# A change to a kernel

A Trainium2 kernel in Tile. Each change is traced through the code before it is run; then its result is given, and at the end why.

## The inputs

From the reference program:

~~~python
D_MODEL = 2048
BATCH = 1
SEQ = 256
DEPTH = 2
DEC_BATCH = 8
DEC_SEQ = 4
PAST_LEN = 2048
PAGE_SIZE = 128
N_MIXERS = 2
N_CONV_LAYERS = (DEPTH + 1) // 2
N_SSM_LAYERS = DEPTH // 2
N_META = 16
D_CONV = D_MODEL
CONV_WIDTH = 3
SSM_GROUP_WIDTH = 16
SSM_GROUPS = D_MODEL // SSM_GROUP_WIDTH
SSM_STATE = 64
D_FF = 4 * D_MODEL
NORM_EPS = 1e-6
kernel_name = "hybrid_shortconv_s5_decoder_step"
~~~

The reference program's inputs, by name, type and shape:

~~~text
x_prompt: float32 [1, 256, 2048]
x_sample: float32 [8, 4, 2048]
state_conv: float32 [1, 8, 2, 2048]
state_ssm_re: float32 [1, 8, 128, 64]
state_ssm_im: float32 [1, 8, 128, 64]
meta_tokens: float32 [16, 2048]
norm_mixer: float32 [2, 2048]
norm_mlp: float32 [2, 2048]
norm_final: float32 [2048]
conv_w_in: float32 [1, 2048, 6144]
conv_w: float32 [1, 3, 2048]
conv_w_out: float32 [1, 2048, 2048]
ssm_lambda_re: float32 [1, 128, 64]
ssm_lambda_im: float32 [1, 128, 64]
ssm_log_step: float32 [1, 128]
ssm_b_re: float32 [1, 128, 64, 16]
ssm_b_im: float32 [1, 128, 64, 16]
ssm_c_re: float32 [1, 128, 16, 64]
ssm_c_im: float32 [1, 128, 16, 64]
ssm_d: float32 [1, 2048]
ssm_glu_w_a: float32 [1, 2048, 2048]
ssm_glu_w_b: float32 [1, 2048, 2048]
mlp_w_up: float32 [2, 2048, 8192]
mlp_w_down: float32 [2, 8192, 2048]
~~~

## The kernel

This version passes the check below. Parts that the changes do not touch are left out, as marked.

~~~python
import math
from contextlib import ExitStack
import concourse.bass as bass
import concourse.tile as tile
from concourse import mybir
from concourse.masks import make_identity
F32 = mybir.dt.float32
F32R = mybir.dt.float32r
I32 = mybir.dt.int32
AF = mybir.ActivationFunctionType
ALU = mybir.AluOpType
PSUM = bass.MemoryType.PSUM
DRAM = bass.MemoryType.DRAM
P = 128
D = 2048
DFF = 8192
NT = D // P
NK = 76
NP = 68
NS = 8
NM = 4
NL = NK - NM
N0 = 4 * NK
N1 = 4 * NL
EPS = 1e-6
LOOK = 2
NRAW = 4
BGOFF = 14
ULAG = 2
WP = 15
EARLY = [(("b", 0), 2), (("a", 0), 2), (("b", 1), 2), (("a", 1), 4), (("b", 2), 6), (("a", 2), 8), (("b", 3), 12)]
LATE = EARLY + [(("a", 3), 0)]
PERSTEP = ((0, 0), (0, 0), (0, 1), (1, 1), (1, 1), (1, 1), (0, 1), (1, 1), (1, 1), (1, 1), (1, 1), (1, 0), (0, 1),
           (1, 1), (1, 1), (1, 0))
class WeightStream:
    def __init__(self, nc, pool, slots):
        self.nc, self.pool, self.slots = nc, pool, slots
        self.raw, self.split = {}, {}
        self.idx = 0
        self.ndma = 0
        self.nprep = 0
        self.limit = len(slots)
    def dma_to(self, n):
        while self.ndma < min(n, self.limit):
            r = self.pool.tile([P, 2, 512], F32, tag="raw", name="raw", bufs=NRAW)
            self.nc.sync.dma_start(out=r, in_=self.slots[self.ndma][0])
            self.raw[self.ndma] = r
            self.ndma += 1
    def prep_to(self, n):
        while self.nprep < min(n, self.limit):
            i = self.nprep
            self.dma_to(i + 1)
            r = self.raw.pop(i)
            hi = self.pool.tile([P, 2, 512], F32R, tag="whi", name="whi", bufs=3)
            lo = self.pool.tile([P, 2, 512], F32R, tag="wlo", name="wlo", bufs=3)
            self.nc.scalar.activation(out=hi, in_=r, func=AF.Copy)
            eng = self.nc.gpsimd if self.slots[i][1] == "pool" else self.nc.vector
            eng.tensor_tensor(out=lo, in0=r, in1=hi.bitcast(F32), op=ALU.subtract)
            self.split[i] = (hi, lo)
            self.nprep += 1
    def take(self):
        i = self.idx
        self.prep_to(i + LOOK + 1)
        self.dma_to(i + LOOK + 1 + NRAW)
        self.idx += 1
        return self.split.pop(i)
def build(ctx, tc, I, O, dbg=None):
    nc = tc.nc
    V, S, G, T = nc.vector, nc.scalar, nc.gpsimd, nc.tensor
    cp = ctx.enter_context(tc.tile_pool(name="cp", bufs=1))
    wp = ctx.enter_context(tc.tile_pool(name="wp", bufs=1))
    rp = ctx.enter_context(tc.tile_pool(name="rp", bufs=1))
    tp = ctx.enter_context(tc.tile_pool(name="tp", bufs=2))
    pp = ctx.enter_context(tc.tile_pool(name="pp", bufs=1, space=PSUM))
    dp = ctx.enter_context(tc.tile_pool(name="dp", bufs=1, space=DRAM))
    ctx.enter_context(tc.manual_schedule())
    banks = pp.tile([P, 4096], F32, name="banks")
    turn = [0]
    def psum():
        turn[0] += 1
        i = (turn[0] - 1) % 7
        return banks[:, i * 512:(i + 1) * 512]
    def psum1():
        return banks[:, 3584:4096]
    slots = []
    def wslot(w, k0, c0, eng="dve"):
        slots.append((w[k0 * P:(k0 + 2) * P, c0:c0 + 512].rearrange("(t p) c -> p t c", p=P), eng))
    def wgroup(w, kts, c0, eng="dve"):
        for k0 in range(kts[0], kts[-1] + 1, 2):
            wslot(w, k0, c0, eng)
    KALL = list(range(NT))
    def wmlp(l):
        up, down = I["mlp_w_up"][l], I["mlp_w_down"][l]
        for f in range(9):
            if f < 8:
                for mg in range(2):
                    wgroup(up, KALL, f * 1024 + mg * 512)
            if f > 0:
                for mg in range(4):
                    wgroup(down, list(range((f - 1) * 8, f * 8)), mg * 512)
    w_in = I["conv_w_in"][0]
    for mg in range(4):
        for off in (D, 2 * D, 0):
            wgroup(w_in, KALL, off + mg * 512)
    for mg in range(4):
        wgroup(I["conv_w_out"][0], KALL, mg * 512)
    wmlp(0)
    gname = {"a": "ssm_glu_w_a", "b": "ssm_glu_w_b"}
    for (n, mg), c in EARLY:
        wgroup(I[gname[n]][0], KALL[:c], mg * 512)
    for (n, mg), c in LATE:
        wgroup(I[gname[n]][0], KALL[c:], mg * 512)
    wmlp(1)
    W = WeightStream(nc, wp, slots)
    tasks = []
    bg = []
    heavy = [True]
    def later(fn, delay=1, front=False):
        if front:
            i = 0
            while i < len(tasks) and tasks[i][2]:
                i += 1
            tasks.insert(i, (W.idx + delay, fn, True))
        else:
            tasks.append((W.idx + delay, fn, False))
    pend = []
    def run_pend():
        p = pend[:]
        pend.clear()
        for f in reversed(p):
            f()
    def pop_tasks(n):
        run_pend()
        if tasks and tasks[0][2] and tasks[0][0] <= W.idx:
            tasks.pop(0)[1]()
            if heavy[0]:
                return
        k = 0
        i = 0
        while i < len(tasks) and k < n:
            if not tasks[i][2] and tasks[i][0] <= W.idx:
                tasks.pop(i)[1]()
                k += 1
            else:
                i += 1
    def flush():
        while tasks or pend:
            run_pend()
            if tasks:
                tasks.pop(0)[1]()
    def slot_order(si, last):
        if last:
            return [(m, kk) for m in range(4) for kk in range(2)]
        order = [(m, kk) for kk in range(2) for m in range(4 if si else 3)]
        if si == 0:
            order += [(3, 0), (3, 1)]
        return order
    def products(ps, kts, rhs, n):
        def mm(m, kk, si, hi, lo):
            xh, xl = rhs(kts[si + kk])
            o = ps[m][:, :n]
            wh, wl = hi[:, kk, m * P:(m + 1) * P], lo[:, kk, m * P:(m + 1) * P]
            T.matmul(out=o, lhsT=wh, rhs=xh, start=si == 0 and kk == 0, stop=False)
            T.matmul(out=o, lhsT=wh, rhs=xl, start=False, stop=False)
            T.matmul(out=o, lhsT=wl, rhs=xh, start=False, stop=si + 2 >= len(kts) and kk == 1)
        return mm
    def group(kts, rhs, n, rate=1, fast=False):
        ps = [psum() for _ in range(4)]
        mm = products(ps, kts, rhs, n)
        for si in range(0, len(kts), 2):
            while si == 0 and len(tasks) > 3 and tasks[3][2]:
                tasks.pop(0)[1]()
            run_pend()
            hi, lo = W.take()
            order = slot_order(si, si + 2 >= len(kts))
            for m, kk in order[:4]:
                mm(m, kk, si, hi, lo)
            pop_tasks(rate)
            for m, kk in order[4:]:
                mm(m, kk, si, hi, lo)
            if len(tasks) > 5 or fast:
                pop_tasks(rate)
            else:
                run_pend()
            if bg:
                f = bg[0]
                if hasattr(f, "__next__"):
                    if next(f, bg) is bg:
                        bg.pop(0)
                else:
                    bg.pop(0)
                    if f is not None:
                        it = f()
                        if hasattr(it, "__next__") and next(it, bg) is not bg:
                            bg.insert(0, it)
        return ps
    ident = cp.tile([P, P], F32, name="ident")
    ones = cp.tile([P, P], F32, name="ones")
    pv = cp.tile([P, P], F32, name="pv")
    a4 = cp.tile([P, 5, 64], F32, name="a4")
    h = cp.tile([P, NT, N0], F32, name="h")
    acc = cp.tile([P, N0], F32, name="acc")
    rstd = cp.tile([P, N0], F32, name="rstd")
    rstd2 = cp.tile([P, N0], F32, name="rstd2")
    one1 = cp.tile([P, 1], F32, name="one1")
    MIX, MLP, FIN, CONV = 0, 32, 64, 80
    def pcol(base, t):
        return pv[:, base + t:base + t + 1]
    V.memset(one1, 1.0)
    V.memset(ones, 1.0)
    make_identity(nc, ident)
    G.memset(acc, 0.0)
    def warm_pe(n):
        ps = psum1()
        for _ in range(n):
            T.matmul(out=ps[:, :P], lhsT=ones, rhs=ones, start=True, stop=True)
    warm_pe(4)
    wc = tp.tile([P, 1], F32, tag="warm", name="wc")
    S.activation(out=wc, in_=one1, func=AF.Sqrt)
    xin = rp.tile([P, 2 * 8 * N0], F32, tag="HID", name="xin", bufs=2)
    xin2 = rp.tile([P, 2 * 8 * N0], F32, tag="HID", name="xin2", bufs=2)
    xc = [xin[:, 0:4096].rearrange("p (j c) -> p j c", j=4), xin2[:, 0:4096].rearrange("p (j c) -> p j c", j=4)]
    big = rp.tile([P, 12000], F32, tag="BIG", name="big")
    vyr = rp.tile([P, 2304], F32, tag="VYR", name="vyr")
    past = big[:, 6400:6656].rearrange("p (t r) -> p t r", t=NT)
    ncv = big[:, 6656:6944].rearrange("p (t r) -> p t r", t=NT)
    meta = I["meta_tokens"].rearrange("(k j) d -> k j d", j=4)
    xpr = I["x_prompt"][0].rearrange("(k j) d -> k j d", j=4)
# ... lines 229 to 231 left out
    def load_xp(c, n):
        nc.sync.dma_start(out=xc[c // 1024][NM:NP, :, c % 1024:c % 1024 + n], in_=xpr[:, :, c:c + n])
# ... lines 234 to 256 left out
    def cols(ap, n):
        v = ap.rearrange("p (j k) -> p j k", j=4)
        return v[:, :, v.shape[2] - n // 4:]
    def square_acc(t, n, eng=None, first=None, tag="sq", late=False):
# ... lines 261 to 264 left out
        if eng is None:
            sq = tp.tile([P, N0], F32, tag=tag, name="sq")
# ... lines 267 to 269 left out
        def add():
            (eng if eng is not None and t < 10 else V).tensor_tensor(out=acc[:, :n], in0=acc[:, :n], in1=sq[:, :n], op=ALU.add)
        if late:
            pend.append(lambda: pend.append(add))
        elif eng is None:
            pend.append(add)
        else:
            add()
    def scale_hi(x, t, n, base):
        S.activation(out=cols(x[:, 0, t, :n], n), in_=cols(h[:, t, :], n), func=AF.Copy, scale=pcol(base, t))
    def scale_lo(x, t, n, base):
        V.scalar_tensor_tensor(out=cols(x[:, 1, t, :n], n), in0=cols(h[:, t, :], n), scalar=pcol(base, t),
                               in1=cols(x[:, 0, t, :n], n).bitcast(F32), op0=ALU.mult, op1=ALU.subtract)
    def norm_tile(x, t, n, base, eng=None):
        square_acc(t, n, eng)
        scale_hi(x, t, n, base)
        pend.append(lambda: scale_lo(x, t, n, base))
    def rsqrt_from(ps, s, y, out, then=None):
        V.tensor_scalar(out=s, in0=ps, scalar1=1.0 / D, scalar2=EPS, op0=ALU.mult, op1=ALU.add)
        S.activation(out=out, in_=s, func=AF.Sqrt)
        def rest():
            V.reciprocal(out=y, in_=out)
            V.tensor_tensor(out=out, in0=y, in1=y, op=ALU.mult)
            V.scalar_tensor_tensor(out=out, in0=out, scalar=-0.5, in1=s, op0=ALU.mult, op1=ALU.mult)
            V.scalar_tensor_tensor(out=out, in0=out, scalar=1.5, in1=y, op0=ALU.add, op1=ALU.mult)
            if then is not None:
                then()
        pend.append(rest)
    def make_rstd(n, then=None):
        ps = psum1()
        T.matmul(out=ps[:, :n], lhsT=ones, rhs=acc[:, :n], start=True, stop=True)
        s = tp.tile([P, N0], F32, tag="sq", name="ns")
        y = tp.tile([P, N0], F32, tag="sq", name="ny")
        rsqrt_from(ps[:, :n], s[:, :n], y[:, :n], rstd[:, :n], then)
    xs = rp.tile([P, 2, NT, N0], F32R, tag="XS", name="xs")
    def params():
        ps = psum1()
        T.transpose(out=ps[:, :32], in_=prow[:32], identity=ident[:32, :32])
        V.tensor_copy(out=pv[:, :32], in_=ps[:, :32])
    def params2():
        ps = psum1()
        T.transpose(out=ps[:, :96], in_=prow2[:96], identity=ident[:96, :96])
        pend.append(lambda: V.tensor_copy(out=pv[:, 32:], in_=ps[:, :96]))
    def load_x(t, ps):
        for j in range(4):
            T.transpose(out=ps[:, j * NK:(j + 1) * NK],
                        in_=xc[t // 8][:NK, j, (t % 8) * P:(t % 8 + 1) * P], identity=ident[:NK, :NK])
        return ps
    def load_cp(t, ps):
        V.tensor_copy(out=h[:, t, :], in_=ps[:, :N0])
        scale_hi(xs, t, N0, MIX)
    def load_tile(t):
        ps = load_x(t, psum1())
        def cp():
            load_cp(t, ps)
            pend.append(lambda: scale_lo(xs, t, N0, MIX))
        pend.append(cp)
    p8 = [load_x(0, psum())]
    params()
    load_cp(0, p8[0])
    for t in range(1, 4):
        p8.append(load_x(t, psum()))
        load_cp(t, p8[t])
        if t == 1:
# ... lines 334 to 337 left out
    for t in range(4, 8):
        p8.append(load_x(t, psum()))
    W.prep_to(3)
    load_cp(4, p8[4])
    def lo_of(*ts):
        pend.append(lambda: [scale_lo(xs, t, N0, MIX) for t in ts])
    def squares(t, n):
        for u in range(t, t + n):
            square_acc(u, N0, G, False)
# ... lines 347 to 352 left out
    def load_past():
        ps = psum1()
        for t in range(NT):
            T.transpose(out=ps[:, t * 16:(t + 1) * 16], in_=scv[:, t * P:(t + 1) * P], identity=ident[:16, :16])
        pend.append(lambda: V.tensor_copy(out=past, in_=ps[:, :256].rearrange("p (t r) -> p t r", t=NT)))
    def rstd_conv():
        make_rstd(N0, lambda: V.tensor_tensor(out=rstd2, in0=rstd, in1=rstd, op=ALU.mult))
    d_b = dp.tile([2, 64, P, 16], F32, name="d_b")
    d_c = dp.tile([2, 64, P, 80], F32, name="d_c")
    d_m1 = dp.tile([NT, 2, 64, 4, 2, 64], F32, name="d_m1")
    d_m2 = dp.tile([NT, 2, 64, 4, 2, 64], F32, name="d_m2")
    d_u = dp.tile([D, N0], F32, name="d_u")
    d_rot = dp.tile([NT, P, 12 * NP], F32, name="d_rot")
    d_t = dp.tile([4, 16, P, 16, 4], F32, name="d_t")
    def prep_tasks():
        L = []
# ... lines 369 to 371 left out
        MAGIC = 12582912.0
        TWO_PI_A, TWO_PI_B = 6.28125, 1.9340515136718750e-3
        TWO_PI_C = 2 * math.pi - TWO_PI_A - TWO_PI_B
        EXPC = [1.0 / math.factorial(k) for k in range(9)]
        def nat(i, n=64):
            return st["vy"][:, i * 64:i * 64 + n]
        def t_alloc():
            st["vy"] = rp.tile([P, 2304], F32, tag="VYR", name="nat")
            st["big"] = rp.tile([P, 12000], F32, tag="BIG", name="prep")
            bg_ = st["big"]
            G.dma_start(out=nat(0), in_=I["ssm_lambda_re"][0])
            G.dma_start(out=nat(1), in_=I["ssm_lambda_im"][0])
            G.dma_start(out=nat(2, 1), in_=I["ssm_log_step"].rearrange("o g -> g o"))
            G.dma_start(out=nat(30, 16), in_=I["ssm_d"][0].rearrange("(g c) -> g c", c=16))
            G.dma_start(out=nat(31, 16), in_=I["norm_mixer"][1].rearrange("(g c) -> g c", c=16))
            G.dma_start(out=bg_[:, 0:1024], in_=I["ssm_b_re"][0].rearrange("g p c -> g (p c)"))
            G.dma_start(out=bg_[:, 1024:2048], in_=I["ssm_b_im"][0].rearrange("g p c -> g (p c)"))
        L.append(t_alloc)
        L += [None] * 3
        def vexp(x, out, ta, tb, tcc):
# ... lines 392 to 405 left out
        def t_exp():
            yield from vexp(nat(2, 1), nat(3, 1), nat(4, 1), nat(5, 1), nat(6, 1))
            yield
            V.tensor_scalar(out=nat(7), in0=nat(0), scalar1=nat(3, 1), scalar2=None, op0=ALU.mult)
            yield from vexp(nat(7), nat(24), nat(4), nat(5), nat(6))
# ... lines 411 to 425 left out
        def cmul(o, a, b):
            t = nat(4)
            V.tensor_tensor(out=nat(o), in0=nat(a), in1=nat(b), op=ALU.mult)
            V.tensor_tensor(out=t, in0=nat(a + 1), in1=nat(b + 1), op=ALU.mult)
            V.tensor_tensor(out=nat(o), in0=nat(o), in1=t, op=ALU.subtract)
            V.tensor_tensor(out=nat(o + 1), in0=nat(a), in1=nat(b + 1), op=ALU.mult)
            V.tensor_tensor(out=t, in0=nat(a + 1), in1=nat(b), op=ALU.mult)
            V.tensor_tensor(out=nat(o + 1), in0=nat(o + 1), in1=t, op=ALU.add)
# ... lines 434 to 453 left out
        def t_wnorm():
            for o, n in ((st["big"][:, 0:1024], 64), (st["big"][:, 1024:2048], 64), (nat(30, 16), 1)):
                v = o.rearrange("g (p c) -> g p c", c=16)
                V.tensor_tensor(out=v, in0=v, in1=nat(31, 16).unsqueeze(1).to_broadcast([P, n, 16]), op=ALU.mult)
                if n > 1:
                    yield
        def t_pow():
            for o, a, b in ((10, 8, 8), (12, 10, 8), (14, 10, 10), (18, 16, 8), (20, 18, 8), (22, 20, 8)):
                cmul(o, a, b)
                if o != 22:
                    yield
        def t_a4():
            ps = psum1()
            for ri in range(2):
                T.transpose(out=ps[:64, ri * P:(ri + 1) * P], in_=nat(14 + ri), identity=ident)
            V.memset(nat(28, P), 0.0)
            for x in range(4):
                T.matmul(out=ps[32 * x:32 * x + 16, 256:256 + P], lhsT=nat(30, 16), rhs=ident, start=True, stop=True)
            yield
            for x in range(4):
                sl = slice(32 * x, 32 * x + 16)
                V.tensor_copy(out=nat(28, 32)[sl].rearrange("r (c s) -> r c s", s=4),
                              in_=ps[sl, 256:256 + P].rearrange("r (c x s) -> r c x s", x=4, s=4)[:, :, x, :])
                V.tensor_copy(out=nat(29, 16)[sl], in_=ident[sl, sl])
            yield
            for g2 in range(2):
                sl = slice(g2 * 64, g2 * 64 + 64)
                re = ps[:64, 0:P].rearrange("p (q g) -> p q g", g=2)[:, :, g2]
                im = ps[:64, P:2 * P].rearrange("p (q g) -> p q g", g=2)[:, :, g2]
                V.tensor_copy(out=a4[sl, 0, :], in_=re)
                V.tensor_copy(out=a4[sl, 1, :], in_=im)
        def t_unit():
            def unit(o, c, s_):
                V.tensor_tensor(out=nat(5), in0=nat(c), in1=nat(c), op=ALU.mult)
                V.tensor_tensor(out=nat(6), in0=nat(s_), in1=nat(s_), op=ALU.mult)
                V.tensor_tensor(out=nat(5), in0=nat(5), in1=nat(6), op=ALU.add)
                V.tensor_scalar(out=nat(5), in0=nat(5), scalar1=-0.5, scalar2=1.5, op0=ALU.mult, op1=ALU.add)
                V.tensor_tensor(out=nat(o), in0=nat(c), in1=nat(5), op=ALU.mult)
                V.tensor_tensor(out=nat(o + 1), in0=nat(s_), in1=nat(5), op=ALU.mult)
            unit(0, 26, 25)
            yield
            cmul(2, 0, 0)
            yield
            cmul(0, 2, 2)
            yield
            unit(0, 0, 1)
            V.tensor_tensor(out=nat(27), in0=nat(24), in1=nat(24), op=ALU.mult)
            V.tensor_tensor(out=nat(27), in0=nat(27), in1=nat(27), op=ALU.mult)
        def t_a4b():
            ps = psum1()
            for x, n in enumerate((27, 0, 1)):
                T.transpose(out=ps[:64, x * P:(x + 1) * P], in_=nat(n), identity=ident)
            yield
            for g2 in range(2):
                sl = slice(g2 * 64, g2 * 64 + 64)
                V.tensor_copy(out=a4[sl, 2:5, :],
                              in_=ps[:64, 0:3 * P].rearrange("p (x q g) -> p x q g", x=3, g=2)[:, :, :, g2])
        L += [t_exp, t_trig, t_abar]
        L.extend([t_wnorm, t_pow, None, t_a4, t_unit, t_a4b])
        def t_w(ri, tau):
            bg_ = st["big"]
            b = [bg_[:, x * 1024:(x + 1) * 1024].rearrange("g (p c) -> g p c", c=16) for x in range(2)]
            tmp = bg_[:, 2048:3072].rearrange("g (p c) -> g p c", c=16)
            wb = bg_[:, 3072:7168].rearrange("g (p t c) -> g p t c", t=4, c=16)
            e = [nat(16 + 2 * tau + x).unsqueeze(2).to_broadcast([P, 64, 16]) for x in range(2)]
            o = wb[:, :, tau, :]
            V.tensor_tensor(out=o, in0=b[ri], in1=e[0], op=ALU.mult)
            yield
            V.tensor_tensor(out=tmp, in0=b[1 - ri], in1=e[1], op=ALU.mult)
            yield
            V.tensor_tensor(out=o, in0=o, in1=tmp, op=ALU.subtract if ri == 0 else ALU.add)
        def t_wm(ri, tau):
            bg_ = st["big"]
            wb = bg_[:, 3072:7168].rearrange("g (p t c) -> g p t c", t=4, c=16)
            mb = bg_[:, 7168:11264].rearrange("g (j c p) -> g j c p", j=4, c=16)
            S.activation(out=mb[:, 3 - tau], in_=wb[:, :, tau, :].rearrange("g p c -> g c p"), func=AF.Copy)
        def t_wout(ri):
            bg_ = st["big"]
            G.dma_start(out=d_b[ri].rearrange("p g c -> g p c"),
                        in_=bg_[:, 3072:7168].rearrange("g (p t c) -> g p t c", t=4, c=16)[:, :, 0, :])
        def t_m1out(ri, a):
            for g in (2 * a, 2 * a + 1):
                G.dma_start(out=d_m1[:, g % 2, :, g // 2, ri, :],
                            in_=st["big"][g::8, 7168:11264].rearrange("t (x p) -> t x p", p=64))
        for ri in range(2):
            for tau in range(4):
                L.append(lambda ri=ri, tau=tau: t_w(ri, tau))
            L += [None]
            for tau in range(4):
                L.append(lambda ri=ri, tau=tau: t_wm(ri, tau))
            L += [None, lambda ri=ri: t_wout(ri)]
            L += [lambda ri=ri, a=a: t_m1out(ri, a) for a in range(4)]
            L += [None] * 6
        def t_cload():
            bg_ = st["big"] = rp.tile([P, 12000], F32, tag="BIG", name="prep2")
            G.dma_start(out=bg_[:, 0:1024], in_=I["ssm_c_re"][0].rearrange("g c p -> g (c p)"))
            G.dma_start(out=bg_[:, 1024:2048], in_=I["ssm_c_im"][0].rearrange("g c p -> g (c p)"))
        def t_cneg():
            bg_ = st["big"]
            S.activation(out=bg_[:, 1024:2048], in_=bg_[:, 1024:2048], func=AF.Copy, scale=-1.0)
        L.extend([t_cload, None, None, None, t_cneg])
        def cbuf(ri, hf):
            off = 4096 + ((ri * 2 + hf) % 2) * 2560
            return st["big"][:, off:off + 2560].rearrange("g (p x) -> g p x", p=32)
        def t_m2(ri, hf, i):
            bg_ = st["big"]
            ps_ = slice(hf * 32, hf * 32 + 32)
            c = [bg_[:, x * 1024:(x + 1) * 1024].rearrange("g (c p) -> g p c", c=16)[:, ps_, :] for x in range(2)]
            if i == 0:
                o = cbuf(ri, hf)[:, :, 0:16]
                S.activation(out=o, in_=c[ri], func=AF.Copy)
                return
            o = cbuf(ri, hf)[:, :, 16:80].rearrange("g p (c i) -> g p c i", i=4)[:, :, :, i - 1]
            tmp = bg_[:, 2048:2560].rearrange("g (p c) -> g p c", c=16)
            a = [nat(8 + 2 * (i - 1) + x)[:, ps_].unsqueeze(2).to_broadcast([P, 32, 16]) for x in range(2)]
            V.tensor_tensor(out=o, in0=c[ri], in1=a[0], op=ALU.mult)
            yield
            V.tensor_tensor(out=tmp, in0=c[1 - ri], in1=a[1], op=ALU.mult)
            yield
            V.tensor_tensor(out=o, in0=o, in1=tmp, op=ALU.add if ri == 0 else ALU.subtract)
        def t_m2out(ri, hf, a):
            cb = cbuf(ri, hf)
            ps_ = slice(hf * 32, hf * 32 + 32)
            if a == 0:
                G.dma_start(out=d_c[ri].rearrange("p g x -> g p x")[:, ps_, :], in_=cb)
            for g in (2 * a, 2 * a + 1):
                G.dma_start(out=d_m2[:, g % 2, ps_, g // 2, ri, :],
                            in_=cb[g::8, :, 16:80])
        for ri in range(2):
            for hf in range(2):
                for i in range(5):
                    L.append(lambda ri=ri, hf=hf, i=i: t_m2(ri, hf, i))
                    L += [None] * (i == 0)
                for a in range(4):
                    L.append(lambda ri=ri, hf=hf, a=a: t_m2out(ri, hf, a))
        L += [None] * 4
        def t_kalloc():
            st["big"] = rp.tile([P, 12000], F32, tag="BIG", name="prep3")
        def kld(c):
            off = (c % 2) * 1536
            b = st["big"]
            return (b[:, off:off + 256].rearrange("r (g c) -> r g c", g=16),
                    b[:, off + 256:off + 1536].rearrange("r (g x) -> r g x", g=16))
        def t_kload(c):
            wl, cl = kld(c)
            gs = slice(c * 16, c * 16 + 16)
            G.dma_start(out=wl, in_=d_b.rearrange("r p g c -> (r p) g c")[:, gs, :])
            G.dma_start(out=cl, in_=d_c.rearrange("r p g x -> (r p) g x")[:, gs, :])
        def toep(j):
            return st["big"][:, 3072 + j * 2048:5120 + j * 2048].rearrange("r (g e i) -> r g e i", e=16, i=4)
        def t_kmm(c):
            wl, cl = kld(c)
            wf = st["big"][:, (c % 2) * 1536:(c % 2) * 1536 + 272]
            ps = psum1()
            for s_ in range(4):
                for x in range(4):
                    g = x * 4 + s_
                    T.matmul(out=ps[32 * x:32 * x + 32, s_ * 80:(s_ + 1) * 80], lhsT=wf[:, g * 16:g * 16 + 32],
                             rhs=cl[:, g, :], start=True, stop=True)
            def ev():
                v = ps[:, :320].rearrange("r (s x) -> r s x", s=4)
                S.activation(out=toep(0)[:, c * 4:c * 4 + 4, :, 0], in_=v[:, :, 0:16], func=AF.Copy)
                S.activation(out=toep(0)[:, c * 4:c * 4 + 4, :, 1:4],
                             in_=v[:, :, 16:80].rearrange("r s (e i) -> r s e i", i=4)[:, :, :, 0:3], func=AF.Copy)
            pend.append(ev)
        def t_d():
            tmp = st["big"][:, 0:512].rearrange("r (g e) -> r g e", e=16)
            G.tensor_tensor(out=tmp, in0=nat(29, 16).unsqueeze(1).to_broadcast([P, 32, 16]),
                            in1=nat(28, 32).unsqueeze(2).to_broadcast([P, 32, 16]), op=ALU.mult)
            G.tensor_tensor(out=toep(0)[:, :, :, 0], in0=toep(0)[:, :, :, 0], in1=tmp, op=ALU.add)
            G.memset(st["big"][:, 5120:11264], 0.0)
        def t_shift(j):
            S.activation(out=toep(j)[:, :, :, j:4], in_=toep(0)[:, :, :, 0:4 - j], func=AF.Copy)
        def t_tout(j):
            dst = d_t[j].rearrange("c (k x s) e i -> c x k (s e i)", x=4, s=4)
            for x in range(4):
                G.dma_start(out=dst[:, x],
                            in_=toep(j)[32 * x:32 * x + 16].rearrange("r (k s) e i -> r k (s e i)", s=4))
        def rot_buf(u):
            return st["big"][:, 6656 + (u % 2) * 1632:6656 + (u % 2 + 1) * 1632]
        def t_rot(u):
            e = rot_buf(u).rearrange("p (q x k) -> p q x k", x=3, k=NP)
            t1, t2 = (st["big"][:, 9920 + i * 512:10432 + i * 512].rearrange("p (q x k) -> p q x k", q=8, x=2)
                      for i in range(2))
            G.memset(e[:, :, 0, 0:1], 1.0)
            G.memset(e[:, :, 1, 0:1], 0.0)
            V.tensor_copy(out=e[:, :, 0:2, 1], in_=a4[:, 3:5, u * 8:u * 8 + 8].rearrange("p x q -> p q x"))
            for n in (1, 2, 4, 8, 16, 32, 64):
                m = min(n, NP - 1 - n)
                src = e[:, :, 0:2, 1:1 + m]
                cn, sn = (e[:, :, x, n:n + 1].unsqueeze(2).to_broadcast([P, 8, 2, m]) for x in range(2))
                a, b = t1[:, :, :, :m], t2[:, :, :, :m]
                V.tensor_tensor(out=a, in0=src, in1=cn, op=ALU.mult)
                V.tensor_tensor(out=b, in0=src[:, :, ::-1], in1=sn, op=ALU.mult)
                if n == 32:
                    yield
                V.tensor_tensor(out=e[:, :, 0, n + 1:n + 1 + m], in0=a[:, :, 0], in1=b[:, :, 0], op=ALU.subtract)
                V.tensor_tensor(out=e[:, :, 1, n + 1:n + 1 + m], in0=a[:, :, 1], in1=b[:, :, 1], op=ALU.add)
                if n in (4, 8, 16):
                    yield
            S.activation(out=e[:, :, 2, :], in_=e[:, :, 1, :], func=AF.Copy, scale=-1.0)
        def t_rotout(u):
            G.dma_start(out=d_rot[2 * u:2 * u + 2].rearrange("t p x -> p t x"),
                        in_=rot_buf(u).rearrange("p (t x) -> p t x", t=2))
        L.append(t_kalloc)
        L += [lambda: t_kload(0), lambda: t_kload(1)]
        L += [None] * 12
        for c in range(8):
            L.append(lambda c=c: t_kmm(c))
            if c < 6:
                L.append(lambda c=c: t_kload(c + 2))
            L += [lambda c=c: t_rot(c), lambda c=c: t_rotout(c)]
        L += [t_d, lambda: t_tout(0)]
        for j in range(1, 4):
            L += [lambda j=j: t_shift(j), lambda j=j: t_tout(j)]
        return L
    ct = [big[:, i * 304:(i + 1) * 304] for i in range(4)]
    vx = [big[:, 1216 + i * 456:1216 + (i + 1) * 456].rearrange("p (b k) -> p b k", b=6) for i in range(4)]
    z = [None, None]
    def rhs_of(x):
        return lambda kt: (x[:, 0, kt, :], x[:, 1, kt, :])
    def rhs_hid(b):
        return lambda kt: (b[kt // 8][:, 0, kt % 8, :], b[kt // 8][:, 1, kt % 8, :])
    def split(src, dh, dl):
        S.activation(out=dh, in_=src, func=AF.Copy)
        pend.append(lambda: V.tensor_tensor(out=dl, in0=src, in1=dh.bitcast(F32), op=ALU.subtract))
    def ev_c(t, i, ps):
        if t < 4:
            S.activation(out=ct[i], in_=ps[:, :N0], func=AF.Copy)
        else:
            V.tensor_tensor(out=ct[i], in0=ps[:, :N0], in1=rstd2, op=ALU.mult)
    def ev_h(t, i, ps):
        v = vx[i]
        vn = v[:, 2:6, :].rearrange("p b k -> p (b k)")
        V.tensor_tensor(out=vn, in0=ps[:, :N0], in1=ct[i], op=ALU.mult)
        if t < 4:
            V.tensor_tensor(out=vn, in0=vn, in1=rstd2, op=ALU.mult)
        G.tensor_copy(out=v[:, 0:2, 1:NP], in_=v[:, 4:6, 0:NP - 1])
        G.memset(v[:, 0:2, 0:1], 0.0)
        G.tensor_copy(out=v[:, 0:2, NP:NK], in_=past[:, t, :].rearrange("p (b s) -> p b s", b=2))
        G.tensor_copy(out=ncv[:, t, :].rearrange("p (b k) -> p b k", b=2), in_=v[:, 4:6, NP - 1:NK])
    def taps(t, i):
        v = vx[i].rearrange("p b k -> p (b k)")
        c = ct[i]
        S.activation(out=c, in_=v[:, 0:N0], func=AF.Copy, scale=pcol(CONV, t))
        def rest():
            for w in (1, 2):
                V.scalar_tensor_tensor(out=c, in0=v[:, w * NK:w * NK + N0], scalar=pcol(CONV + 16 * w, t), in1=c,
                                       op0=ALU.mult, op1=ALU.add)
            V.tensor_tensor(out=c, in0=c, in1=rstd, op=ALU.mult)
        pend.append(rest)
    def ev_b(t, i, ps):
        c1 = tp.tile([P, N0], F32, tag="ea", name="c1")
        V.tensor_tensor(out=c1, in0=ps[:, :N0], in1=ct[i], op=ALU.mult)
        zt = z[t // 8]
        split(c1, zt[:, 0, t % 8, :], zt[:, 1, t % 8, :])
    for mg in range(4):
        for part in range(3):
            if mg == 0 and part == 0:
                later(rstd_conv, 7)
            ps = group(KALL, rhs_of(xs), N0, fast=mg == 0 and part == 0)
            if mg % 2 == 0 and part == 2:
                z[mg // 2] = rp.tile([P, 2, 8, N0], F32R, tag="HID", name="z", bufs=2)
            for i in range(4):
                t = mg * 4 + i
                if part == 0:
                    later(lambda t=t, i=i, p=ps[i]: ev_c(t, i, p), front=True)
                    if mg == 0 and i == 3:
                        later(params2)
                        later(load_past)
                elif part == 1:
                    later(lambda t=t, i=i, p=ps[i]: ev_h(t, i, p), front=True)
                    later(lambda t=t, i=i: taps(t, i), 2 + i)
                else:
                    later(lambda t=t, i=i, p=ps[i]: ev_b(t, i, p), front=True)
    def h_add(t, ps, n):
        hv = cols(h[:, t, :], n)
        V.tensor_tensor(out=hv, in0=hv, in1=cols(ps[:, :n], n), op=ALU.add)
    cvt = [None]
    def conv_state_out(c):
        if c == 0:
            cvt[0] = rp.tile([P, 2304], F32, tag="VYR", name="cvt")
        cv = cvt[0]
        ps = psum1()
        for t in range(4):
            T.transpose(out=ps[:18, t * P:(t + 1) * P], in_=ncv[:, c * 4 + t, :], identity=ident)
        def ev():
            S.activation(out=cv[:18, c * 512:(c + 1) * 512], in_=ps[:18, :512], func=AF.Copy)
            if c == 3:
                for b in range(2):
                    G.dma_start(out=O[2][0, 0, b:b + 1, :], in_=cv[b * 9:b * 9 + 1, :D])
                    G.dma_start(out=O[5][0, :, b, :], in_=cv[b * 9 + 1:b * 9 + 9, :D])
        pend.append(ev)
    xs_mlp = rp.tile([P, 2, NT, N0], F32R, tag="XS", name="xs_m0")
    def ev_out(x, t, ps, n, base):
        h_add(t, ps, n)
        norm_tile(x, t, n, base)
    bg += [None] * BGOFF + prep_tasks()
    for mg in range(4):
        ps = group(KALL, rhs_hid(z), N0)
        for i in range(4):
            later(lambda t=mg * 4 + i, p=ps[i]: ev_out(xs_mlp, t, p, N0, MLP), front=True)
        if mg == 0:
            for c in range(4):
                later(lambda c=c: conv_state_out(c))
    if dbg and dbg.get("stage") == 1:
        flush()
        nc.sync.dma_start(out=dbg["h"], in_=h)
        return
    def ev_up(hb, i, ps, n):
        zt = tp.tile([P, N0], F32, tag="ea", name="zt")
        V.tensor_tensor(out=zt[:, :n], in0=ps[:, :n], in1=rstd[:, :n], op=ALU.mult)
        at = tp.tile([P, N0], F32, tag="eb", name="at")
        V.scalar_tensor_tensor(out=at[:, :n], in0=zt[:, :n], scalar=0.0, in1=zt[:, :n], op0=ALU.max, op1=ALU.mult)
        split(at[:, :n], hb[:, 0, i, :n], hb[:, 1, i, :n])
    def mlp(x, n, base, last_ev):
        later(lambda: make_rstd(n), 5)
        hb = [None] * 8
        for f in range(9):
            if f < 8:
                hb[f] = rp.tile([P, 2, 8, N0], F32R, tag="HID", name="hid", bufs=2)
                for mg in range(2):
                    ps = group(KALL, lambda kt: (x()[:, 0, kt, :n], x()[:, 1, kt, :n]), n)
                    for i in range(4):
                        later(lambda b=hb[f], k=mg * 4 + i, p=ps[i]: ev_up(b, k, p, n), front=True)
            if f > 0:
                b = hb[f - 1]
                for mg in range(4):
                    ps = group(range(8), lambda kt: (b[:, 0, kt, :n], b[:, 1, kt, :n]), n)
                    for i in range(4):
                        t = mg * 4 + i
                        later(lambda t=t, p=ps[i]: h_add(t, p, n), front=True)
                        if f == 8 and mg == 3:
                            last_ev(t)
                    if f == 8 and mg < 3:
                        for i in range(4):
                            last_ev(mg * 4 + i)
    ssm = {}
    gh = [None, None]
    def ssm_alloc():
        xr = ssm["xr"] = rp.tile([P, 2 * NT * N0], F32, tag="XS", name="ssm_xr")
        vy = rp.tile([P, 2304], F32, tag="VYR", name="vy")
        b = ssm["big"] = rp.tile([P, 12000], F32, tag="BIG", name="ssm_big")
        ssm["m1"] = [xr[:, i * 512:(i + 1) * 512].rearrange("p (n m) -> p n m", m=64) for i in range(4)]
        ssm["m2"] = [xr[:, 2048 + i * 512:2560 + i * 512].rearrange("p (n m) -> p n m", m=64) for i in range(3)]
        ssm["tt"] = [xr[:, 3584 + i * 256:3840 + i * 256].rearrange("p (n m) -> p n m", m=64) for i in range(2)]
        ssm["rot"] = [xr[:, 4096 + i * 816:4096 + (i + 1) * 816] for i in range(3)]
        ssm["tmp"] = [xr[:, 6544 + i * 544:6544 + (i + 1) * 544] for i in range(3)]
        ssm["yt"] = [xr[:NK, 8176 + i * 512:8688 + i * 512] for i in range(2)]
        sel = ssm["sel"] = xr[:, 9200:9712].rearrange("p (j m) -> p j m", j=4)
        ssm["S"] = [vy[:, i * 608:(i + 1) * 608].rearrange("p (q r k) -> p q r k", q=4, r=2) for i in range(2)]
        ssm["rho"] = [vy[:, 1216 + i * 544:1760 + i * 544] for i in range(2)]
        ssm["sg"] = [vy[:, i * N1:(i + 1) * N1] for i in range(8)]
        ssm["part"] = b[:, 0:32 * N1].rearrange("p (a n) -> p a n", n=N1)
        ssm["U"] = b[:, 4608:4608 + 64 * NK].rearrange("p (q k) -> p q k", q=64)
        ssm["st"] = [b[:, 8064 + i * 512:8576 + i * 512] for i in range(2)]
        ssm["F0"] = b[:, 9472:10624].rearrange("p (s r q) -> p s r q", s=9, r=2)
        ssm["H0"] = b[:, 10624:11648].rearrange("p (s r q) -> p s r q", s=8, r=2)
        ssm["fin"] = [b[:, 9472:10624], b[:, 10624:11776]]
        G.memset(vy, 0.0)
        G.memset(sel, 0.0)
        for j in range(4):
            for g2 in range(2):
                G.memset(sel[:, j, g2 * 64 + j * 16:g2 * 64 + j * 16 + 16], 1.0)
        for t in range(2):
            load_m1(t)
            load_rot(t)
        load_m1(2)
        load_rot(2)
        for t in range(2):
            load_t(t)
            load_m2(t)
        load_m1(3)
        load_m2(2)
        ssm["h0"] = b[:, 0:1024].rearrange("p (r a x) -> p r a x", r=2, a=4)
        for ri, n in enumerate(("state_ssm_re", "state_ssm_im")):
            nc.sync.dma_start(out=ssm["h0"][:, ri],
                              in_=I[n][0].rearrange("(a b) (q g) p -> (b q) a (g p)", a=4, g=2))
    def ssm_h0(ri):
        ps = psum()
        for a in range(4):
            T.transpose(out=ps[:, a * P:(a + 1) * P], in_=ssm["h0"][:, ri, a, :], identity=ident)
        pv_ = ps[:, :512].rearrange("p (s q) -> p s q", s=NS)
        return lambda: S.activation(out=ssm["H0"][:, :, ri, :], in_=pv_, func=AF.Copy)
    def u_out(t):
        nc.sync.dma_start(out=d_u[t * P:(t + 1) * P, :], in_=h[:, t, :])
    def u_in(ta, tb):
        v = d_u.rearrange("(q g c) (j k) -> g j c q k", g=2, c=16, j=4)
        for g2 in range(2):
            for j in range(4):
                r = g2 * 64 + j * 16
                nc.sync.dma_start(out=ssm["U"][r:r + 16, ta * 4:tb * 4, :], in_=v[g2, j][:, ta * 4:tb * 4, :])
    HALF = (slice(0, 64), slice(64, 128))
    def load_m1(t):
        nc.sync.dma_start(out=ssm["m1"][t % 4], in_=d_m1[t].rearrange("g x q r p -> (g x) (q r) p"))
    def load_m2(t):
        nc.sync.dma_start(out=ssm["m2"][t % 3], in_=d_m2[t].rearrange("g x q r p -> (g x) (q r) p"))
    def load_t(t):
        for g2, g in enumerate(HALF):
            nc.sync.dma_start(out=ssm["tt"][t % 2][g],
                              in_=d_t.rearrange("j c g e i -> (j c) g (e i)")[:, t * 8 + g2:t * 8 + 8:2, :])
    def load_rot(t):
        nc.sync.dma_start(out=ssm["rot"][t % 3], in_=d_rot[t])
    xbank = [banks[:, o:o + 1024].rearrange("p (q x) -> p q x", q=4) for o in (2048, 1024)]
    ybank = [banks[:NK, 3072 + g * 512:3328 + g * 512] for g in range(2)]
    cbank = banks[:, 3072:3072 + N0].rearrange("p (i k) -> p i k", i=4)
    GBANK = (0, 1, 2, 3)
    def xst(t):
        return xbank[t == 1][:, :, 0:2 * NK].rearrange("p q (r k) -> p q r k", r=2)
    def st_m1(t):
        m = ssm["m1"][t % 4]
        x = xst(t)
        for q in range(4):
            for r in range(2):
                for g in HALF:
                    T.matmul(out=x[g, q, r, :], lhsT=m[g, q * 2 + r, :], rhs=ssm["U"][g, t * 4 + q, :],
                             start=True, stop=True)
        if t + 4 < NT:
            load_m1(t + 4)
    def v3(ap):
        return ap.rearrange("p (q r k) -> p q r k", q=4, r=2)
    def rot_of(t):
        e = ssm["rot"][t % 3].rearrange("p (q x k) -> p q x k", q=4, x=3)
        return e[:, :, 0:1, :].to_broadcast([P, 4, 2, NP]), e[:, :, 1:3, :]
    def st_samples(t):
        qs = slice(t * 4, t * 4 + 4)
        S.activation(out=ssm["F0"][:, 1:9, :, qs].rearrange("p s r q -> p q r s"), in_=xst(t)[:, :, :, NP:NK], func=AF.Copy)
        S.activation(out=ssm["S"][t % 2][:, :, :, NP:NK], in_=ssm["H0"][:, :, :, qs].rearrange("p s r q -> p q r s"),
                     func=AF.Copy)
    def rho_fill(t):
        S.activation(out=v3(ssm["rho"][t % 2])[:, :, :, 1:],
                     in_=a4[:, 2, t * 4:t * 4 + 4].unsqueeze(2).unsqueeze(3).to_broadcast([P, 4, 2, NP - 1]), func=AF.Copy)
# ... lines 886 to 906 left out
    def st_scan_samples():
        x, y = (s_.rearrange("p (s q) -> p s q", s=NS) for s_ in ssm["st"])
        src = ssm["H0"]
        ar, ai = (a4[:, k, :].unsqueeze(1).to_broadcast([P, NS, 64]) for k in (0, 1))
        for ri in range(2):
            d = ssm["F0"][:, 1:9, ri]
            G.tensor_tensor(out=x, in0=ar, in1=src[:, :, ri], op=ALU.mult)
            G.tensor_tensor(out=y, in0=ai, in1=src[:, :, 1 - ri], op=ALU.mult)
            G.tensor_tensor(out=x, in0=x, in1=y, op=ALU.subtract if ri == 0 else ALU.add)
            G.tensor_tensor(out=d, in0=d, in1=x, op=ALU.add)
    def st_t(t):
        for q in range(4):
            for g2, g in enumerate(HALF):
                T.matmul(out=ybank[g2][:, q * 64:(q + 1) * 64], lhsT=ssm["U"][g, t * 4 + q, :], rhs=ssm["tt"][t % 2][g, q, :],
                         start=q == 0, stop=False)
        if t + 2 < NT:
            load_t(t + 2)
    def st_y(t):
        for n in range(8):
            q, r = n // 2, n % 2
            for g2, g in enumerate(HALF):
                T.matmul(out=ybank[g2][:, q * 64:(q + 1) * 64], lhsT=ssm["S"][t % 2][g, q, r, :], rhs=ssm["m2"][t % 3][g, n, :],
                         start=False, stop=n == 7)
        if t + 3 < NT:
            load_m2(t + 3)
        y = ssm["yt"][t % 2].rearrange("k (i q g e) -> k g i q e", i=4, q=4, g=2)
        for g2 in range(2):
            S.activation(out=y[:, g2], in_=ybank[g2].rearrange("k (q e i) -> k i q e", q=4, i=4), func=AF.Copy)
    ready = [0]
    def st_c(t):
        y = ssm["yt"][t % 2].rearrange("k (i x) -> k i x", i=4)
        for i in range(4):
            T.transpose(out=cbank[:, i, :], in_=y[:, i, :], identity=ident[:NK, :NK])
        gt = tp.tile([P, N0], F32, tag="eb", name="gt")
        S.activation(out=gt[:, :N1].rearrange("p (i k) -> p i k", i=4), in_=cbank[:, :, NM:], func=AF.Gelu_apprx_tanh)
        gt_hi, gt_lo = g_at(t)
        S.activation(out=gt_hi, in_=gt[:, :N1], func=AF.Copy)
        def lo():
            V.tensor_tensor(out=gt_lo, in0=gt[:, :N1], in1=gt_hi.bitcast(F32), op=ALU.subtract)
            ready[0] = t + 1
        return lo
    def g_at(t):
        if gh[t // 8] is None:
            gh[t // 8] = rp.tile([P, NT, N1], F32R, tag="HID", name=f"g{t // 8}", bufs=2)
        return gh[t // 8][:, t % 8, :], gh[t // 8][:, 8 + t % 8, :]
    def warm_table(func):
        w = tp.tile([P, 1], F32, tag="warm", name="warm")
        S.activation(out=w, in_=one1, func=func)
    alloc_done = [False]
    def ssm_pre(t):
        def sa():
            if not alloc_done[0]:
                ssm_alloc()
                alloc_done[0] = True
            square_acc(t, N0, tag="ea" if t % 2 else "sq", late=t > 11)
            if t == 5:
                warm_table(AF.Sqrt)
            u_out(t)
            if t == 7:
                later(lambda: u_in(0, 8), ULAG, True)
        later(sa, 1, t > 11)
# ... lines 968 to 985 left out
    def scale_u(t):
        u = ssm["U"][:, t * 4:t * 4 + 4, :]
        V.tensor_tensor(out=u, in0=u, in1=rT.unsqueeze(1).to_broadcast([P, 4, NK]), op=ALU.mult)
    part = ssm["part"]
    pslot = {g: i for i, (g, c) in enumerate(LATE)}
    def rhs_g(kt):
        return g_at(kt)
    nbank = [0]
    def early():
        for (n, mg), c in EARLY:
            kts = KALL[:c]
            ps = []
            for _ in range(4):
                k = GBANK[nbank[0] % 4]
                nbank[0] += 1
                ps.append(banks[:, k * 512:(k + 1) * 512])
            mm = products(ps, kts, rhs_g, N1)
            for si in range(0, c, 2):
# ... lines 1004 to 1012 left out
        for _ in range(4):
            k = GBANK[nbank[0] % 4]
            nbank[0] += 1
            first.append(banks[:, k * 512:(k + 1) * 512])
        mm = products(first, kts, rhs_g, N1)
        for si in range(0, len(kts), 2):
# ... lines 1019 to 1022 left out
    def warm_pe0(n):
        for _ in range(n):
            T.matmul(out=banks[:, 0:P], lhsT=ones, rhs=ones, start=True, stop=True)
# ... lines 1026 to 1029 left out
    def run_slots(n):
        while n and need[0] is not None and need[0] <= ready[0]:
            need[0] = next(work, None)
            n -= 1
        return n
# ... lines 1035 to 1070 left out
    def fin_tr(a):
        ps = psum1()
        n = 4 if a < 2 else 1
        for s in range(n):
            T.transpose(out=ps[:, s * P:(s + 1) * P], in_=fin[0][:, (a * 4 + s) * P:(a * 4 + s + 1) * P], identity=ident)
        S.activation(out=fin[1][:, a * 512:a * 512 + n * P], in_=ps[:, :n * P], func=AF.Copy)
        if a == 2:
            fv = fin[1].rearrange("r (s x) -> r s x", s=9)
            for ri in range(2):
                rows = slice(ri * 64, ri * 64 + 64)
                G.dma_start(out=O[3 + ri][0, 0].rearrange("(q g) p -> q (g p)", g=2), in_=fv[rows, 0, :])
                G.dma_start(out=O[6 + ri][0].rearrange("s (q g) p -> q s (g p)", g=2), in_=fv[rows, 1:9, :])
# ... lines 1083 to 1086 left out
    def ev_gb(mg, i, ps, pt):
        sg = ssm["sg"][(mg % 2) * 4 + i]
        V.tensor_tensor(out=pt, in0=pt, in1=ps[:, :N1], op=ALU.add)
        S.activation(out=sg, in_=pt, func=AF.Sigmoid)
    def ev_ga(mg, i, ps, pt):
        t = mg * 4 + i
        sg = ssm["sg"][(mg % 2) * 4 + i]
        if pt is not None:
            V.tensor_tensor(out=pt, in0=pt, in1=ps[:, :N1], op=ALU.add)
        V.tensor_tensor(out=sg, in0=sg, in1=ps[:, :N1] if pt is None else pt, op=ALU.mult)
        hv = cols(h[:, t, :], N1)
        V.tensor_tensor(out=hv, in0=hv, in1=cols(sg, N1), op=ALU.add)
        tasks.append((W.idx, lambda: norm_l1(t), False))
    def norm_l1(t):
        if xs_l1[0] is None:
            xs_l1[0] = rp.tile([P, 2, NT, N0], F32R, tag="XS", name="xs_m1")
        norm_tile(xs_l1[0], t, N1, MLP + 16)
# ... lines 1104 to 1109 left out
    def fin_ev(t):
        def fe():
            if "xf" not in fb:
                fb["xf"] = rp.tile([P, 2 * NT * N0], F32, tag="XS", name="xf")
                fb["out"] = rp.tile([P, 12000], F32, tag="BIG", name="yout")
                warm_table(AF.Sqrt)
            square_acc(t, N1, tag="ea" if t % 2 else "sq", late=t > 11)
            S.activation(out=cols(fb["xf"][:, t * N1:(t + 1) * N1], N1), in_=cols(h[:, t, :], N1), func=AF.Copy,
                         scale=pcol(FIN, t))
        later(fe, 1, t > 11)
# ... lines 1120 to 1145 left out
_INS = ["x_prompt", "x_sample", "state_conv", "state_ssm_re", "state_ssm_im", "meta_tokens",
# ... lines 1147 to 1149 left out
_OUTS = [(1, 256, D), (8, 4, D), (1, 1, 2, D), (1, 1, 128, 64), (1, 1, 128, 64),
         (1, 8, 2, D), (1, 8, 128, 64), (1, 8, 128, 64)]
def kernel(**inputs):
# ... lines 1153 to 1157 left out
    for n in _INS:
        a = np.ascontiguousarray(inputs[n])
        arrays[f"in_{n}"] = a
        ins[n] = nc.dram_tensor(f"in_{n}", a.shape, mybir.dt.from_np(a.dtype), kind="ExternalInput").ap()
    for i, s in enumerate(_OUTS):
        outs.append(nc.dram_tensor(f"out_{i}", s, F32, kind="ExternalOutput").ap())
# ... lines 1164 to 1168 left out
~~~

## The check

Each version is built for the chip and then run in the instruction-level simulator with its race detector on. The run must end, and the outputs must be finite and agree with the reference within bounds. A version can fail by a data race, a semaphore race, a deadlock, NaN or inf, wrong values, a read of memory that it has not written, or a refusal by the build. The simulator fills memory that was never written with NaN and refuses most reads of bytes that still belong to an earlier tile. Tile gives a tile its slot at its first write; tiles of one tag take their slots in the order in which the code first writes them, while other ready work may be reordered; a deadlock over slots is found when the kernel is built.

## Change 1, to the kernel above

~~~diff
--- before.py
+++ after.py
@@ -25,7 +25,7 @@
 EPS = 1e-6
 LOOK = 2
 NRAW = 4
-BGOFF = 14
+BGOFF = 9
 ULAG = 2
 WP = 15
 EARLY = [(("b", 0), 2), (("a", 0), 2), (("b", 1), 2), (("a", 1), 4), (("b", 2), 6), (("a", 2), 8), (("b", 3), 12)]
@@ -660,9 +660,12 @@
         L += [None] * 12
         for c in range(8):
             L.append(lambda c=c: t_kmm(c))
-            if c < 6:
-                L.append(lambda c=c: t_kload(c + 2))
-            L += [lambda c=c: t_rot(c), lambda c=c: t_rotout(c)]
+            L.append(lambda c=c: t_rot(c))
+            def t_io(c=c):
+                t_rotout(c)
+                if c < 6:
+                    t_kload(c + 2)
+            L.append(t_io)
         L += [t_d, lambda: t_tout(0)]
         for j in range(1, 4):
             L += [lambda j=j: t_shift(j), lambda j=j: t_tout(j)]
~~~

### Trace

1. Hunk one: `BGOFF` goes from 14 to 9, so `bg += [None] * BGOFF + prep_tasks()` puts `t_alloc` at index 9. It touches tags VYR (`nat`) and BIG (`prep`), one slot each. Hunk two: `t_kload(c + 2)` moves from just after `t_kmm(c)` to behind `t_rotout(c)`, both in one list item `t_io`. It touches the `kld` halves, `rot_buf`, `d_rot`, `d_b`, `d_c` and the Pool DMA queue.

2. When does index 9 run? `group` takes one `bg` item per step, and `group(KALL, ...)` has 8 steps. Conv-out mg=0 uses indices 0 to 7, mg=1 step 0 uses index 8, and mg=1 step 1 uses index 9. The old index 14 was mg=1 step 6.

3. What has run by mg=1 step 1? First the queue left by conv-in. In the last part 2, four `ev_h` go in steps 0 and 1 and the four `taps` go in steps 2 to 5. The four `ev_b` then go in mg=0 steps 0 to 2. The list is therefore empty when mg=0 ends, and it receives four front `ev_out` and four ordinary `conv_state_out`, all due at W.idx+1.

4. mg=1 step 0: `len(tasks) > 3 and tasks[3][2]` pops one `ev_out`, leaving 3+4. After `take`, `pop_tasks(1)` pops a second and returns because `heavy[0]` is True. Six remain, so `len(tasks) > 5` pops a third. The `bg` item is index 8, None.

5. mg=1 step 1: `pop_tasks` pops the fourth `ev_out` and returns at `if heavy[0]`. Four tasks remain, so only `run_pend` follows. Then `bg` index 9 runs `t_alloc`. No `conv_state_out` has run. They come at steps 2, 3, 4 and 5, the last `ev` in the `run_pend` ending step 5. Index 14 fell immediately after that, at step 6.

6. Which tiles does this reorder? `t_alloc` makes `nat` under VYR and writes it by `G.dma_start(out=nat(0), ...)`. At step 2 `conv_state_out(0)` does `cvt[0] = rp.tile([P, 2304], F32, tag="VYR", name="cvt")`, written by `S.activation(out=cv[:18, ...])`. The order in VYR is now `nat`, `cvt`, so the write of `cvt` waits for the release of `nat`. On BIG, `prep` is written at step 1 while `conv_state_out` still has to read `ncv`, a view of `big` (`big[:, 6656:6944]`). The write of `prep` waits for those transposes.

7. Do these waits close a cycle, or could they merely delay? `nat` has readers such as `t_wnorm`, which multiplies `st["big"][:, 0:1024]` by `nat(31, 16)`. It needs the `prep` loads. Those loads need `big` released, thus the `ncv` transposes of c=1 to 3. Those transposes write `psum1()`, the same bank each time, so c=1 must wait until the `ev` of c=0 has read that bank. That `ev` writes `cv`, which needs `nat` released, which needs `t_wnorm`. The loop is closed by data and slot dependencies alone, so no reordering among engines opens it. Both tags have `bufs=1` from the pool, so there is no second slot.

8. Could the slots escape this through partial overlap, since `prep` first writes columns 0 to 2047 and `ncv` lies at 6656? A slot belongs to a whole tile, and `big` keeps it until its last accessor. Columns do not help.

9. Hunk two: does `t_kmm(c+2)` still find its load? The order is kmm(c), rot(c), t_io(c), kmm(c+1), rot(c+1), t_io(c+1), kmm(c+2), so load c+2 is traced before its reader. It overwrites half c%2 after `t_kmm(c)` read it, and Tile tracks that WAR. Loads 0 and 1 stay ahead of the loop, and c=5 loads chunk 7, the last.

10. `t_io` binds `c=c`, so the late call sees its own index. It returns None, and `hasattr(it, "__next__")` is false, so it is finished in one step. `t_rot` is a generator and is drained before `t_io` becomes `bg[0]`, hence `rot_buf(c)` is complete before `t_rotout`. The DMA operands are unchanged and legal. The six fewer items only bring `t_d` and the rest earlier; `t_d` still follows all `t_kmm`. This hunk adds no fault.

11. Weighing: the hoisted `t_alloc` claims VYR and BIG before `cvt` is written and before `ncv` is read, which gives a cycle on every schedule. It is met while the kernel is built, ahead of any numeric effect. The forecast is a deadlock over slots.

Verdict before the run: it deadlocks (chance of passing: 3 in 100).

### Result

The version deadlocked.

~~~text
DeadlockException: Deadlock detected!
Tile prep_3755 (needed by I-3761, InstDMACopy from kernel.py::387) is waiting for a slot of tag 'BIG' of pool 'rp' (bufs=1); all of that tag's slots are held by big_99.
Tile cvt_3781 (needed by I-3798, InstActivation from kernel.py::744) is waiting for a slot of tag 'VYR' of pool 'rp' (bufs=1); all of that tag's slots are held by nat_3754.
Tile raw_3803 (needed by I-3804, InstDMACopy from kernel.py::46) is waiting for a slot of tag 'raw' (without tag= or offset=, a tile's tag is its name) of pool 'wp' (bufs=4); all of that tag's slots are held by raw_3646, raw_3680, raw_3722, raw_3767.
If the tiles on a line above must be live at the same time, raise bufs= for their tag or give some of them another tag.
  line 1167, in kernel: with tile.TileContext(nc) as tc, ExitStack() as ctx:
~~~

## Trying a fix

Step 7 of the trace found this fault. prep_3755 (line 387, I-3761) waits for big_99 on BIG; cvt_3781 (line 744, I-3798) waits for nat_3754 on VYR. The raw_3803 line is the weight stream queued behind them. A repair must trace conv_state_out ahead of t_alloc, keeping 9.

~~~diff
--- before.py
+++ after.py
@@ -510,5 +510,5 @@
                               in_=ps[:64, 0:3 * P].rearrange("p (x q g) -> p x q g", x=3, g=2)[:, :, :, g2])
         L += [t_exp, t_trig, t_abar]
-        L.extend([t_wnorm, t_pow, None, t_a4, t_unit, t_a4b])
+        L.extend([t_wnorm, t_pow] + [None] * 6 + [t_a4, t_unit, t_a4b])
         def t_w(ri, tau):
             bg_ = st["big"]
@@ -754,10 +754,10 @@
     bg += [None] * BGOFF + prep_tasks()
     for mg in range(4):
+        if mg == 0:
+            for c in range(4):
+                later(lambda c=c: conv_state_out(c))
         ps = group(KALL, rhs_hid(z), N0)
         for i in range(4):
             later(lambda t=mg * 4 + i, p=ps[i]: ev_out(xs_mlp, t, p, N0, MLP), front=True)
-        if mg == 0:
-            for c in range(4):
-                later(lambda c=c: conv_state_out(c))
     if dbg and dbg.get("stage") == 1:
         flush()
~~~

Queued behind the four ev_b, the conv_state_out tasks run in steps 2 to 5 of mg=0, before index 9, so cvt precedes nat and ncv is read before prep. The five added None items put t_a4 and t_a4b back at their passing steps: both hold psum1 across a yield, where make_rstd might overwrite it. Left-out lines and the shifted vector work are the remaining risk, and it is small. Chance of passing: 90 in 100.

The patched version passed the check.

The run confirms that the slot deadlock is gone with `BGOFF = 9` kept; the patched version was not run on a chip. The patch cures the fault by queuing `conv_state_out` one group earlier. The five added None items give up the five steps that the smaller `BGOFF` had gained for everything from `t_a4` on, which is most of the list; the items from `t_alloc` to `t_pow` keep them. No run tested them alone, and that `make_rstd` would otherwise overwrite `psum1` there is a guess over left-out lines.

## Why change 1 failed

The rule comes from the statement about Tile under The check: a tile gets its slot at its first write, and tiles of one tag are first written in code order. VYR and BIG have one slot each (`bufs=1`), so everything that must finish before such a slot is released has to be free of any tile queued behind it. Before the change, index 14 put `t_alloc` at step 6, after the last `ev` of `conv_state_out`; that order alone protected `cvt` and `ncv`.

On a chip. The build stops while the instructions are being ordered, so no program exists and nothing reaches a chip.

The trace in hindsight. The forecast was right. Step 7 decided it, joining the VYR and BIG waits into one cycle; steps 3 to 5 supply the schedule, and a recount agrees. The result settles the slot holders. It does not print the link through `psum1()` or `t_wnorm`, which rests on the code. The `raw` wait was not foreseen. The regrouping into `t_io` stayed in the patched version, which passed, but it was not run by itself. Steps 2 to 5 assume that the left-out lines, such as 347 to 352, leave nothing in `bg` or `tasks` by the start of conv-out, and that lines 369 to 371 put nothing ahead of `t_alloc`; the slot holders in the message agree with that.

To carry over. When a constant moves the point where background work first writes a one-slot tag, count the steps up to that point and list the tasks traced after it that still use the tile in the slot or first write another tile of that tag. Such a task alone may only make one tile wait for another; under `manual_schedule()` it already deadlocks the build if the waiting write stands ahead, on the same engine, of a use that must finish before the slot is released. The build deadlocks when the last uses of the tile in the slot depend, through data, a shared bank or another slot, on the tile that waits for it.
